# A change to a kernel

A Trainium2 kernel in raw Bass. Each change is traced through the code before it is run; then its result is given, and at the end why.

## The inputs

From the reference program:

~~~python
D_MODEL = 1024
BATCH = 1
SEQ = 256
DEPTH = 2
N_EVEN = (DEPTH + 1) // 2
N_ODD = DEPTH // 2
ROPE_THETA = 10000.0
NORM_EPS = 1e-6
MLA_HEADS = 8
MLA_Q_LORA = 384
MLA_KV_LORA = 256
MLA_NOPE = 64
MLA_ROPE = 32
MLA_V = 64
ATTN_Q_BLOCK = 128
MOBA_HEADS = 8
MOBA_HEAD_DIM = 64
MOBA_BLOCK = 256
MOBA_TOPK = 3
MOBA_Q_CHUNK = 32
MOBA_QKV = 3 * MOBA_HEADS * MOBA_HEAD_DIM
SPLIT_POINTS = (MLA_Q_LORA, MLA_Q_LORA + MLA_KV_LORA, MLA_Q_LORA + MLA_KV_LORA + MLA_ROPE)
D_IN_PROJ = MLA_Q_LORA + MLA_KV_LORA + MLA_ROPE + MOBA_QKV
D_MIX = MLA_HEADS * MLA_V + MOBA_HEADS * MOBA_HEAD_DIM
CONV_WIDTH = 31
PEER_HEADS = 8
PEER_N_KEYS = 128
PEER_N_EXPERTS = PEER_N_KEYS * PEER_N_KEYS
PEER_D_KEY = 256
PEER_D_HALF = PEER_D_KEY // 2
PEER_TOPK = 16
PEER_TOKEN_CHUNK = 128
kernel_name = "hybrid_mla_moba_conformer_peer"
~~~

The reference program's inputs, by name, type and shape:

~~~text
x: float32 [1, 256, 1024]
positions: int32 [1, 256]
norm_mix: float32 [2, 1024]
norm_ffn: float32 [2, 1024]
norm_final: float32 [1024]
attn_w_in: float32 [1, 1024, 2208]
mla_q_norm: float32 [1, 384]
mla_w_uq: float32 [1, 384, 768]
mla_kv_norm: float32 [1, 256]
mla_w_ukv: float32 [1, 256, 1024]
attn_w_out: float32 [1, 1024, 1024]
conv_w_in: float32 [1, 1024, 2048]
conv_b_in: float32 [1, 2048]
conv_w_dw: float32 [1, 31, 1024]
conv_b_dw: float32 [1, 1024]
conv_ln_g: float32 [1, 1024]
conv_ln_b: float32 [1, 1024]
conv_w_out: float32 [1, 1024, 1024]
conv_b_out: float32 [1, 1024]
peer_w_q: float32 [2, 1024, 2048]
peer_subkeys: float32 [2, 8, 2, 128, 128]
peer_u: float32 [2, 16384, 1024]
peer_v: float32 [2, 16384, 1024]
~~~

## The kernel

This version passes the check below. Parts that the changes do not touch are left out, as marked.

~~~python
from contextlib import ExitStack
import numpy as np
import concourse.bass as bass
from concourse import mybir
P = 128
SEQ, D = 256, 1024
TILES = SEQ // P
KD = D // P
LAYERS = 2
EPS = 1e-6
THETA = 10000.0
HEADS = 8
Q_LORA, KV_LORA, NOPE, ROPE, VD = 384, 256, 64, 32, 64
# ... lines 14 to 21 left out
TAPS = 31
KEYS, TOPK, HALF = 128, 16, 128
EXPERTS = KEYS * KEYS
NF = ROPE // 2 + HD // 2
PHASES = LAYERS * TILES
CHUNK = 512
# ... lines 28 to 41 left out
C_BIN = C_MIX + LAYERS * KD
C_BDW = C_BIN + 2 * KD
C_LNG = C_BDW + KD
C_LNB = C_LNG + KD
C_QN = C_LNB + KD
C_KVN = C_QN + Q_LORA // P
C_TAPS = C_KVN + KV_LORA // P
COLS = C_TAPS + KD * TAPS
# ... lines 50 to 53 left out
N_PROJ, N_NORM = 2 + len(PROJ_CHUNKS), 2
# ... lines 55 to 58 left out
J_W = J_OT2 + 2
N_MIX = J_W + 2
J_GLU, J_ACC, J_Z, J_CW = 2, 2 + KD, 4 + KD, 6 + KD
N_CONV = J_CW + 2
SECOND = 3000
PROJ_AT = [0, SECOND]
OUT_AT = SECOND + 4
MIX_AT = [N_PROJ, N_PROJ + J_OT + N_NORM + 2]
NORM_AT = [MIX_AT[0] + J_OT, MIX_AT[1] + N_MIX]
PROJ_JOB = [[2, 3, 4, 5, 6], [SECOND + 2, NORM_AT[0] + N_NORM, OUT_AT + KD, NORM_AT[0] + N_NORM + 1, SECOND + 3]]
WIN_AT = [3, 1, 0, 2]
CONV_AT = [NORM_AT[1] + N_NORM, NORM_AT[1] + 2 * N_NORM + N_CONV]
NORM_AT += [CONV_AT[0] + N_CONV, CONV_AT[1] + N_CONV]
BANKS = 3
PEER = 6000
# ... lines 74 to 82 stand in the diff
def rep_place(G):
    p, g = divmod(G, GROUPS)
    return 1 + p * (HEADS + GROUPS) + (HEADS + g if g else 0 if p == 0 else 2)
def t_job(H):
    return EARLY_T + head_place(H)
def s_job(H):
    return EARLY_S + head_place(H)
def rep_jobs(G):
    return EARLY_T + rep_place(G), EARLY_S + rep_place(G)
def head_no(H):
    return (H % HEADS + QUAD * (H < HEADS)) % HEADS
def bank_no(j):
    if j >= PEER:
        return BANKS + (j - PEER) // 1000
    return j % BANKS if j < SECOND else BANKS + (j - SECOND) % BANKS
def turn_no(j):
    if j >= PEER:
        return (j - PEER) % 1000
    return (j if j < SECOND else j - SECOND) // BANKS
HEAD_W = KD * 2 * HALF + 2 * KEYS
HEAD_A, HEAD_K = KD // 2 * 2 * HALF, KD * 2 * HALF
# ... lines 104 to 125 stand in the diff
    return NORM_SLOT[p - 1] + 3 + 4 * h
def build(nc, x_in, pos_in, cols_in, const_in, mask_in, w_in, w_uq, w_ukv, w_out, c_in, c_out, c_bout,
          heads_in, gains_in, table, out):
    f32, bf16, i32, u32 = mybir.dt.float32, mybir.dt.bfloat16, mybir.dt.int32, mybir.dt.uint32
    ALU, ACT, AX = mybir.AluOpType, mybir.ActivationFunctionType, mybir.AxisListType
    ctx = ExitStack()
    with ctx:
        def sb(name, words, dt=f32):
            return ctx.enter_context(nc.sbuf_tensor(name, [P, words], dt))
        def sem(name):
            return ctx.enter_context(nc.semaphore(name))
        ident = sb("ident", P)
        ident16 = sb("ident16", P, bf16)
        ident32 = sb("ident32", QT)
        rep = sb("rep", GROUPS * P)
# ... lines 141 to 143 left out
        cols = sb("cols", COLS)
        trig = sb("trig", TILES * 2 * NF)
        x = sb("x", TILES * D)
# ... lines 147 to 163 left out
        size = dict(uq=3 * NQ, ukv=2 * D, wout=KD * D, proj=TILES * D_IN, vmla=TILES * MOBA, qT=HEADS * P,
                    mqT=HEADS // 2 * P, kT=HEADS * SEQ, mkT=HEADS // 2 * SEQ, pp=4 * SEQ, o=D, sums=2 * ATTN_HEADS)
        conv_size = dict(cin=KD * 2 * D, cout=KD * CHUNK, uT=KD * (TAPS - 1 + SEQ), acc=D, v=D)
        arena = sb("arena", max(sum(size.values()), sum(conv_size.values())))
# ... lines 168 to 178 left out
        proj = [part["proj"][:, t * D_IN:(t + 1) * D_IN] for t in range(TILES)]
        vmla = [part["vmla"][:, t * MOBA:(t + 1) * MOBA] for t in range(TILES)]
# ... lines 181 to 186 left out
        pb = [part["pp"][:, i * SEQ:(i + 1) * SEQ] for i in range(2)]
        pT = [part["pp"][:, (2 + i) * SEQ:(3 + i) * SEQ].rearrange("p (k t) -> p k t", k=TILES) for i in range(2)]
        pb2 = part["pp"][:, 0:2 * SEQ]
        pT2 = part["pp"][:, 2 * SEQ:4 * SEQ]
        o = part["o"]
        qsb = o[:, 0:NQ]
        hT2_ = xnr[1].rearrange("p (k t) -> p k t", k=KD)
        hTs = [hT_, hT2_]
        cTs = [hT_, hT2_]
        cin = part["cin"].rearrange("p (j k n) -> p j k n", j=4, k=KD)
        kept = part["cin"][:, 0:(HEADS - 1) * HEAD_W]
        cout = part["cout"].rearrange("p (k n) -> p k n", k=KD)
        uT = part["uT"].rearrange("p (c t) -> p c t", c=KD)
        acc = part["acc"].rearrange("p (c t) -> p c t", c=KD)
# ... lines 201 to 207 stand in the diff
        cand = eq[:, 0:2 * KEYS]
        junk = eq[:, :].bitcast(bf16)
        top = sb("top", 2 * TOPK)
        topi = sb("topi", 2 * TOPK, u32)
        topf = sb("topf", 2 * TOPK)
        best = sb("best", TOPK)
        pos = sb("pos", TOPK, u32)
        pos2 = sb("pos2", 2 * TOPK, u32)
        sel = sb("sel", 2 * TOPK)
        idx = [sb(f"idx{i}", TOPK, u32) for i in range(2)]
        nbest = sb("nbest", 1)
        e_g = sb("e_g", TOPK)
        e_sum = sb("e_sum", 1)
        e_inv = sb("e_inv", 1)
# ... lines 222 to 227 left out
        posi = sb("posi", TILES, i32)
        posf = sb("posf", TILES)
        rnorm = sb("rnorm", TILES)
# ... lines 231 to 243 left out
        banks = [ctx.enter_context(nc.psum_tensor(f"bank{b}", [P, CHUNK], f32)) for b in range(BANKS)]
        banks += [qpsum, tpsum, spsum]
        def y_of(G, j):
            return ypsum[j * QT:(j + 1) * QT, G % 2 * CHUNK:G % 2 * CHUNK + DQ]
        ident_in, consts_in = sem("ident_in"), sem("consts_in")
        early_in = sem("early_in")
        x_loaded = [sem(f"x_loaded{t}") for t in range(TILES)]
        win_in = [sem(f"win_in{n}") for n in range(len(PROJ_CHUNKS))]
        uq_in, ukv_in, wout_in = sem("uq_in"), sem("ukv_in"), sem("wout_in")
        head_a_in, head_b_in, keys_in, kept_in = sem("head_a_in"), sem("head_b_in"), sem("keys_in"), sem("kept_in")
        gain_in = sem("gain_in")
        cin_in = [sem(f"cin_in{j}") for j in range(4)]
        cout_a_in, cout_b_in, cbias_in = sem("cout_a_in"), sem("cout_b_in"), sem("cbias_in")
        out_sent = sem("out_sent")
        bank_full = [sem(f"bank_full{b}") for b in range(2 * BANKS)]
        bank_free = [sem(f"bank_free{b}") for b in range(2 * BANKS)]
        dve_step, act_step = sem("dve_step"), sem("act_step")
        rnorm_ready, hn_ready, xn_ready = sem("rnorm_ready"), sem("hn_ready"), sem("xn_ready")
# ... lines 262 to 268 stand in the diff
        best_ready, exp_ready, gates_ready = sem("best_ready"), sem("exp_ready"), sem("gates_ready")
        dot_ready, wts_ready = sem("dot_ready"), sem("wts_ready")
        ring_free, settled = sem("ring_free"), sem("settled")
        row_in = [sem(f"row_in{b}") for b in range(RING)]
        y_taken, final_ready, id_ready = sem("y_taken"), sem("final_ready"), sem("id_ready")
        def full(eng, j):
            eng.wait_ge(bank_full[bank_no(j)], turn_no(j) + 1)
        def emptied(eng, j):
            eng.wait_ge(bank_free[bank_no(j)], turn_no(j) + 1)
        def bank_of(eng, j):
            if turn_no(j):
                eng.wait_ge(bank_free[bank_no(j)], turn_no(j))
            return banks[bank_no(j)]
        def held(eng, signal, count):
# ... lines 283 to 286 left out
        class Own:
            def __init__(self, eng, signal):
                self.eng, self.sem, self.n = eng, signal, 0
            def did(self, ins):
                ins.then_inc(self.sem, 1)
                self.n += 1
            def wait(self, back=0):
                self.eng.wait_ge(self.sem, self.n - back)
            def then(self, ins):
                self.did(ins)
                self.wait()
# ... lines 298 to 301 left out
        def _(sp):
# ... lines 303 to 310 left out
            def load_gain(p):
                n = min(p // TILES, LAYERS)
                sp.dma_start(xn, gains_in[n:n + 1, :].to_broadcast([P, D])).then_inc(gain_in, 16)
            def load_early(s, i):
                at_ = s * HEAD_W + i * W2
                sp.dma_start(early_q[s][i], heads_in[0][:, at_:at_ + W2]).then_inc(early_in, 16)
            def load_early_keys(s):
                sp.dma_start(early_keys[s], heads_in[0][:, s * HEAD_W + HEAD_K:(s + 1) * HEAD_W]).then_inc(early_in, 16)
            def load_head(H):
                layer, h = H // (TILES * HEADS), head_no(H)
                if H:
                    sp.wait_ge(head_taken, H)
                else:
                    full(sp, EARLY_Q)
                sp.dma_start(head[:, 0:HEAD_A], heads_in[layer][:, h * HEAD_W:h * HEAD_W + HEAD_A]).then_inc(head_a_in, 16)
                if H:
                    full(sp, q_job(H - 1))
                sp.dma_start(head[:, HEAD_A:HEAD_K], heads_in[layer][:, h * HEAD_W + HEAD_A:h * HEAD_W + HEAD_K]).then_inc(head_b_in, 16)
                full(sp, s_job(H - 1) if H else EARLY_S)
                sp.dma_start(head[:, HEAD_K:HEAD_W], heads_in[layer][:, h * HEAD_W + HEAD_K:(h + 1) * HEAD_W]).then_inc(keys_in, 16)
            def load_conv_out(n):
                t, i = (0, n) if n < 2 else (1, 1)
                at_ = out_half(t, i) * CHUNK * KD
# ... lines 334 to 336 left out
                sp.dma_start(part["cout"][:, 0:m], c_out[:, at_:at_ + m]).then_inc(cout_a_in, 16)
                if n:
                    full(sp, CONV_AT[n - 1] + J_CW)
                sp.dma_start(part["cout"][:, m:2 * m], c_out[:, at_ + m:at_ + 2 * m]).then_inc(cout_b_in, 16)
            def load_conv_bias(t):
                full(sp, CONV_AT[t] + J_ACC)
                full(sp, CONV_AT[t] + J_ACC + 1)
# ... lines 344 to 348 left out
            full(sp, PROJ_JOB[1][0])
# ... lines 350 to 352 left out
            full(sp, PROJ_JOB[1][4])
            load_gain(0)
            full(sp, MIX_AT[0] + J_HEAD + 3 * (HEADS - 1))
# ... lines 356 to 359 left out
            for p in range(PHASES):
                if p == 2:
                    full(sp, CONV_AT[1] + J_GLU + KD - 1)
# ... lines 363 to 365 left out
                full(sp, rep_jobs(p * GROUPS + 3)[1])
                load_gain(p + 1)
                if p == 0:
                    sp.wait_ge(x_mixed, TILES)
# ... lines 370 to 379 left out
            for t in range(TILES):
                sp.wait_ge(final_ready, t + 1)
                sp.dma_start(out[t * P:(t + 1) * P, :], xt(t)).then_inc(out_sent, 16)
            sp.wait_ge(out_sent, 16 * TILES)
        @block.gpsimd
        def _(pool):
            pool.sem_inc(ring_free, RING)
            for n in range(ALL_SLOTS):
# ... lines 388 to 391 left out
                if n < RING:
                    c = WIN_AT.index(n // 2)
                    if n % 2 == 0:
                        full(pool, PROJ_JOB[1][c])
# ... lines 396 to 401 left out
        def _(pe):
            def mm(o_, l, r, start, stop, **kw):
                return nc.tensor.matmul(o_, l, r, start=start, stop=stop, **kw)
            def transposes(j, srcs, rows_=P):
                bank = bank_of(pe, j)
                for i, s in enumerate(srcs):
                    last = nc.tensor.transpose(bank[0:rows_, i * P:(i + 1) * P], s, ident[:, :])
                last.then_inc(bank_full[bank_no(j)], 1)
# ... lines 410 to 412 left out
            def gemm(j, lhs, rhs, width, half=None):
                bank = banks[bank_no(j)] if half == 1 else bank_of(pe, j)
                n = len(lhs)
                for k in range(n // 2 if half == 1 else 0, n // 2 if half == 0 else n):
                    last = mm(bank[:, 0:width], lhs[k], rhs[k], k == 0, k == n - 1)
                if half != 0:
                    last.then_inc(bank_full[bank_no(j)], 1)
# ... lines 420 to 423 left out
            def project(t, c, ks=range(KD)):
# ... lines 425 to 431 left out
                bank = bank_of(pe, j) if ks[0] == 0 else banks[bank_no(j)]
                for k in ks:
                    last = mm(bank[:, 0:w], hTs[t][:, k, :], win_[c][:, k, :], k == 0, k == KD - 1)
                if ks[-1] == KD - 1:
                    last.then_inc(bank_full[bank_no(j)], 1)
# ... lines 437 to 440 left out
            def add_output(k):
# ... lines 442 to 444 left out
                for half in range(2):
                    last = mm(ypsum[:, half * CHUNK:(half + 1) * CHUNK], hT_[:, k, :], wout[:, k, half * CHUNK:(half + 1) * CHUNK],
# ... lines 447 to 449 left out
            def fill(a):
                if a < 2:
                    project(1, 4, range(4 * a, 4 * a + 4))
                if a - 1 in OUT_HEADS:
                    add_output(OUT_HEADS.index(a - 1))
                if a in OUT_HEADS:
                    turn_output(OUT_HEADS.index(a))
# ... lines 457 to 485 left out
            def scores(t, a):
# ... lines 487 to 490 left out
                bank = bank_of(pe, j)
                mm(bank[:, 0:W], ident16[:, :], mask16[:, SEQ - W:SEQ], True, False)
# ... lines 493 to 497 left out
                mm(bank[:, 0:W], l, r, False, True).then_inc(bank_full[bank_no(j)], 1)
# ... lines 499 to 508 left out
            def scores2(q):
# ... lines 510 to 513 left out
                bank = bank_of(pe, j)
                for i, a in enumerate(PAIR_HEADS[q]):
                    mm(bank[:, i * SEQ:(i + 1) * SEQ], ident16[:, :], mask16[:, :], True, False)
# ... lines 517 to 521 left out
                    last = mm(bank[:, i * SEQ:(i + 1) * SEQ], l, r, False, True)
                last.then_inc(bank_full[bank_no(j)], 1)
            def turn_weights2(q):
                j = MIX_AT[1] + J_HEAD + 3 * q
                emptied(pe, j)
                transposes(j + 1, [pb2[:, i * P:(i + 1) * P] for i in range(2 * TILES)])
            def weigh_values2(q):
                j = MIX_AT[1] + J_HEAD + 3 * q
                emptied(pe, j + 1)
                bank = bank_of(pe, j + 2)
                for i, a in enumerate(PAIR_HEADS[q]):
                    for s in range(TILES):
                        val = vmla[s][:, a * VD:(a + 1) * VD] if a < HEADS else \
                            proj[s][:, OFF_MV + (a - HEADS) * HD:OFF_MV + (a - HEADS + 1) * HD]
                        last = mm(bank[:, i * VD:(i + 1) * VD], pT2[:, (i * TILES + s) * P:(i * TILES + s + 1) * P], val,
                                  s == 0, s == TILES - 1)
                last.then_inc(bank_full[bank_no(j + 2)], 1)
            def turn_outputs(t):
                pe.wait_ge(o_ready, 1)
                turn_over(MIX_AT[t] + J_OT2, o)
            def mix_out(t, i, half=None):
                if i == 0 and half != 1:
                    emptied(pe, MIX_AT[t] + J_OT2)
                    emptied(pe, MIX_AT[t] + J_OT2 + 1)
# ... lines 546 to 554 stand in the diff
                    pe.wait_ge(cin_in[c // 2], 16)
                bank = bank_of(pe, j) if g == 0 else banks[bank_no(j)]
                cs = g * 256 + (c % 2) * P
                for k in range(KD):
# ... lines 559 to 575 stand in the diff
                    emptied(pe, CONV_AT[t] + J_Z + 1)
                pe.wait_ge(cout_b_in if half else cout_a_in, 16 * (t + i + 1))
                last = gemm(CONV_AT[t] + J_CW + i, [hT_[:, k, :] for k in range(KD)], [cout[:, k, :] for k in range(KD)], CHUNK, half)
                if half == 0:
                    last.then_inc(cout_taken, 1)
            def beside_attention(s):
                for h in range(QUAD, HEADS):
                    heads_at(h, s - rest_slot(0, h))
                if s == 3:
                    latents(1)
                if s in (6, 7):
                    queries(1, s - 6)
                if s in (10, 11):
                    keys_values(1, s - 10)
                if s == 15:
# ... lines 591 to 595 left out
                for q, S in enumerate(PAIR_SLOT):
                    if s == S:
                        scores2(q)
                    if s == S + 3:
                        turn_weights2(q)
                    if s == S + 5:
                        weigh_values2(q)
                if s == 79:
                    turn_outputs(1)
                if s in (82, 83, 84, 85):
                    mix_out(1, (s - 82) // 2, (s - 82) % 2)
            def beside_conv(t, s):
                if s == 4:
                    pe.wait_ge(hn_ready, t + 1)
                    turn_over(CONV_AT[t], v)
# ... lines 611 to 621 stand in the diff
                    turn_over(CONV_AT[t] + J_Z, v)
                if s in (85, 86):
                    conv_out(t, 0, s - 85)
                if s in (90, 91):
                    conv_out(t, 1, s - 90)
            def turn_input(p):
                pe.wait_ge(xn_ready, p + 1)
                turn_over(NORM_AT[p], xn)
            def replicate(G):
                for j, half in zip(rep_jobs(G), range(2)):
                    bank = bank_of(pe, j)
                    g = G % GROUPS
                    mm(bank[:, :], rep[:, g * P:(g + 1) * P], xn[:, half * CHUNK:(half + 1) * CHUNK], True, True)\
                        .then_inc(bank_full[bank_no(j)], 1)
            def early_heads():
                bank = bank_of(pe, EARLY_Q)
                pe.wait_ge(early_in, 16 * QUAD * (KD // 2 + 1))
                for k in range(KD):
                    for s in range(QUAD):
                        last = mm(bank[s * QT:(s + 1) * QT, 0:2 * HALF], xnT[:, k, 0:QT],
                                  early_q[s][k // 2][:, k % 2 * 2 * HALF:(k % 2 + 1) * 2 * HALF],
                                  k == 0, k == KD - 1, skip_group_check=True)
                last.then_inc(bank_full[bank_no(EARLY_Q)], 1)
                emptied(pe, EARLY_Q)
                transposes(EARLY_T, [q_t[:, c * HALF:(c + 1) * HALF] for c in range(2)])
                emptied(pe, EARLY_T)
                bank = bank_of(pe, EARLY_S)
                for c in range(2):
                    for s in range(QUAD):
                        last = mm(bank[s * QT:(s + 1) * QT, c * KEYS:(c + 1) * KEYS], q_T[:, c * P + s * QT:c * P + (s + 1) * QT],
                                  early_keys[s][:, c * KEYS:(c + 1) * KEYS], True, True, skip_group_check=True)
                last.then_inc(bank_full[bank_no(EARLY_S)], 1)
            def head_queries(H):
# ... lines 655 to 658 left out
                bank = bank_of(pe, q_job(H))
# ... lines 660 to 664 left out
                for k in range(KD):
                    if streamed and k == KD // 2:
                        pe.wait_ge(head_b_in, (H + 1) * 16)
                    at_ = (h - 1) * HEAD_W + k * 2 * HALF
                    last = mm(bank[:, 0:2 * HALF], xnT[:, k, :], wq_[:, k, :] if streamed else kept[:, at_:at_ + 2 * HALF],
# ... lines 670 to 672 left out
                last.then_inc(bank_full[bank_no(q_job(H))], 1)
# ... lines 674 to 676 left out
            def head_scores(H):
                p, h = divmod(H, HEADS)
                emptied(pe, t_job(H))
                bank = bank_of(pe, s_job(H))
                at_ = (h - 1) * HEAD_W + HEAD_K
# ... lines 682 to 684 left out
                keys = skT if streamed else kept[:, at_:at_ + 2 * KEYS]
                for c in range(2):
                    last = mm(bank[:, c * KEYS:(c + 1) * KEYS], q_T[:, c * P:(c + 1) * P], keys[:, c * KEYS:(c + 1) * KEYS], True, True)
                last.then_inc(bank_full[bank_no(s_job(H))], 1)
            def seed(G):
                g, t = G % GROUPS, G // GROUPS % TILES
                held(pe, y_taken, G - 1)
                for j in range(QUAD):
                    mm(y_of(G, j), ident[:, g * QT:(g + 1) * QT], xt(t)[:, j * DQ:(j + 1) * DQ], True, False, skip_group_check=True)
            def add_slot(n):
# ... lines 695 to 697 left out
                for j in range(QUAD):
                    last = mm(y_of(G, j), w, row(b)[:, D + j * DQ:D + (j + 1) * DQ], False, n % GROUP_SLOTS == GROUP_SLOTS - 1,
# ... lines 700 to 756 left out
            for n in range(ALL_SLOTS):
# ... lines 758 to 767 left out
                for g, at_ in REP_SLOTS.items():
                    if s == at_:
# ... lines 770 to 773 left out
        def _(act):
            own = Own(act, act_step)
            def run(out_, in_, func=ACT.Copy, **kw):
                return nc.scalar.activation(out_, in_, func, **kw)
            def free(j, ins):
                ins.then_inc(bank_free[bank_no(j)], 1)
            def take(j, out_, n=CHUNK, rows_=P, **kw):
                full(act, j)
                free(j, run(out_, banks[bank_no(j)][0:rows_, 0:n], **kw))
            def take_scaled(j, dst, k0, count, col):
                full(act, j)
                for i in range(count):
                    last = run(dst[:, k0 + i, :], banks[bank_no(j)][:, i * P:(i + 1) * P], scale=cols[:, col + i:col + i + 1])
                free(j, last)
# ... lines 788 to 790 left out
            def project(t, c):
                n, w = PROJ_CHUNKS[c]
                act.wait_ge(rnorm_ready, t + 1)
                take(PROJ_JOB[t][c], proj[t][:, n:n + w], w, scale=rnorm[:, t:t + 1])
# ... lines 795 to 805 left out
            def keys_values(t, i):
                j = MIX_AT[t] + J_KV + i
                if i == 0:
                    full(act, j)
                    free(j, run(kfull[:, :, 0:NOPE], banks[bank_no(j)][:, :].rearrange("p (h d) -> p h d", h=HEADS)))
                else:
                    take(j, vmla[t])
            def turned_keys(j, dst, rows_):
                full(act, j)
                free(j, run(dst, banks[bank_no(j)][0:rows_, :].rearrange("p (h t) -> p h t", h=4)))
            def turn_queries(t):
                for i in range(2):
                    take(MIX_AT[t] + J_QT + i, qT[0:QK, 4 * i:4 * i + 4, :].rearrange("p h t -> p (h t)"), rows_=QK, scale=QK ** -0.5)
# ... lines 819 to 821 left out
            def turn_moba(t):
                take(MIX_AT[t] + J_MQT, mqT[:, :, :].rearrange("p h t -> p (h t)"), scale=HD ** -0.5)
                turned_keys(MIX_AT[t] + J_MKT, mkT[:, :, t * P:(t + 1) * P], P)
            def exponentials(t, a):
                j, W = MIX_AT[t] + J_HEAD + 3 * a, (t + 1) * P
                act.wait_ge(max_ready, t * ATTN_HEADS + a + 1)
                if a >= 2:
                    emptied(act, j - 5)
                free(j, run(pb[a % 2][:, 0:W], banks[bank_no(j)][:, 0:W], ACT.Exp,
                            bias=nmax[:, a % 2:a % 2 + 1], accum_out=rows[:, a:a + 1]))
            def exponentials2(q):
                j = MIX_AT[1] + J_HEAD + 3 * q
                act.wait_ge(max_ready, ATTN_HEADS + q + 1)
                if q:
                    full(act, j - 2)
                for i in range(2):
                    last = run(pb2[:, i * SEQ:(i + 1) * SEQ], banks[bank_no(j)][:, i * SEQ:(i + 1) * SEQ], ACT.Exp,
                               bias=nmax[:, i:i + 1], accum_out=rows[:, 2 * q + i:2 * q + i + 1])
                free(j, last)
# ... lines 841 to 868 stand in the diff
                for k in range(4):
                    c = 4 * i + k
                    last = run(hT_[:, c, :], banks[bank_no(j)][:, k * P:(k + 1) * P], ACT.Silu,
                               scale=cols[:, C_LNG + c:C_LNG + c + 1], bias=cols[:, C_LNB + c:C_LNB + c + 1])
                free(j, last)
            def beside_attention(s):
                for h in range(QUAD, HEADS):
                    heads_at(h, s - rest_slot(0, h))
                if s == 5:
                    latents(1)
                if s in (8, 9):
                    queries(1, s - 8)
                if s in (12, 13):
                    keys_values(1, s - 12)
                if s == 17:
                    turn_queries(1)
                if s == 19:
                    turn_keys(1)
                if s == 21:
                    turn_moba(1)
                for q, S in enumerate(PAIR_SLOT):
                    if s == S + 2:
                        exponentials2(q)
                if s == 81:
                    turn_outputs(1)
            def beside_conv(t, s):
                J = CONV_AT[t]
                if s == 6:
                    for i in range(2):
                        take_scaled(J + i, hT_, 4 * i, 4, C_MIX + KD + 4 * i)
# ... lines 899 to 908 stand in the diff
                if s == 85:
                    for i in range(2):
                        silu(t, i)
            def turn_input(p):
                for i in range(2):
                    take(NORM_AT[p] + i, xnT[:, 4 * i:4 * i + 4, :].rearrange("p k t -> p (k t)"))
            def replicate(G):
                held(act, dot_ready, (G - 1) * GROUP_SLOTS)
                for j, half in zip(rep_jobs(G), range(2)):
                    take(j, xnr[G % 2][:, half * CHUNK:(half + 1) * CHUNK])
            def head_queries(H):
                take(q_job(H), q_t, 2 * HALF)
            def head_turn(H):
                take(t_job(H), q_T, 2 * P)
            def head_scores(H):
# ... lines 924 to 927 left out
                full(act, j)
                for g in range(p == 0 and hq == 0, GROUPS):
                    last = run(scores_of(g * PER_GROUP + hq, slice(i * QT, (i + 1) * QT)), banks[bank_no(j)][g * QT:(g + 1) * QT, 0:2 * KEYS])
                free(j, last)
            def peer_exp(R):
                act.wait_ge(best_ready, R + 1)
                held(act, gates_ready, 2 * R)
                run(e_g[:, :], best[:, :], ACT.Exp, bias=nbest[:, 0:1], accum_out=e_sum[:, 0:1]).then_inc(exp_ready, 1)
            def weigh_slot(n):
                R, k = divmod(n, TOPK)
                act.wait_ge(dot_ready, n + 1)
                own.then(run(gel[:, k:k + 1], dot[:, k:k + 1], ACT.Gelu))
# ... lines 940 to 945 left out
                run(wts[:, n % WTS * QT:(n % WTS + 1) * QT], gident[:, k * QT:(k + 1) * QT], scale=gel[:, k:k + 1]).then_inc(wts_ready, 1)
            def take_group(G):
                g, t = G % GROUPS, G // GROUPS % TILES
                act.wait_ge(ring_free, RING + min((G + 1) * GROUP_SLOTS + 1, ALL_SLOTS))
                for j in range(QUAD):
                    last = run(xt(t)[g * QT:(g + 1) * QT, j * DQ:(j + 1) * DQ], y_of(G, j))
# ... lines 952 to 967 left out
            for dst, src in ((ident[:, :], const_in[:, K_ID:K_ID + P]), (cols[:, :], cols_in[:, :])):
# ... lines 969 to 978 left out
            run(trig[:, :], trig[:, :], ACT.Sin).then_inc(id_ready, 1)
# ... lines 980 to 990 left out
            for a in range(ATTN_HEADS):
# ... lines 992 to 994 left out
                if a - 1 in OUT_HEADS:
                    output_block(OUT_HEADS.index(a - 1))
# ... lines 997 to 999 left out
            take(EARLY_Q, q_t, 2 * HALF)
# ... lines 1001 to 1012 left out
            for n in range(ALL_SLOTS):
# ... lines 1014 to 1026 left out
                for g, at_ in REP_SLOTS.items():
                    if s == at_ + 2:
# ... lines 1029 to 1033 left out
        def _(dve):
            own = Own(dve, dve_step)
            V = nc.vector
            def free(j, ins):
                ins.then_inc(bank_free[bank_no(j)], 1)
            def power(var, w, y, tmp):
                yi, vi = y.bitcast(i32), var.bitcast(i32)
                own.then(V.tensor_scalar(smalli[:, 0:w], vi, 1, None, ALU.logical_shift_right))
                own.then(V.tensor_scalar(yi, smalli[:, 0:w], -1.0, float(0x5f3759df), ALU.mult, ALU.add))
                for _ in range(3):
                    own.then(V.scalar_tensor_tensor(out=tmp, in0=y, scalar=-0.5, in1=y, op0=ALU.mult, op1=ALU.mult))
                    own.then(V.tensor_tensor(tmp, tmp, var, ALU.mult))
                    own.then(V.scalar_tensor_tensor(out=y, in0=tmp, scalar=1.5, in1=y, op0=ALU.add, op1=ALU.mult))
            def mean_square(src, n, c, to=junk):
                own.then(V.tensor_tensor_reduce(out=to[:, 0:n], in0=src, in1=src, scale=1.0, scalar=0.0,
                                                op0=ALU.mult, op1=ALU.add, accum_out=small[:, c:c + 1]))
                own.then(V.tensor_scalar(small[:, c:c + 1], small[:, c:c + 1], 1.0 / n, EPS, ALU.mult, ALU.add))
# ... lines 1051 to 1059 left out
            def rotate(src, heads, half, t, f0):
# ... lines 1061 to 1064 left out
                own.did(V.tensor_tensor(a, x1, s, ALU.mult))
                own.then(V.tensor_tensor(b, x2, s, ALU.mult))
                own.did(V.tensor_tensor(x1, x1, c, ALU.mult))
                own.then(V.tensor_tensor(x2, x2, c, ALU.mult))
                own.did(V.tensor_tensor(x1, x1, b, ALU.subtract))
                own.then(V.tensor_tensor(x2, x2, a, ALU.add))
            def latents(t):
# ... lines 1072 to 1076 left out
                V.tensor_scalar(proj[t][:, 0:Q_LORA], proj[t][:, 0:Q_LORA], small[:, 2:3], None, ALU.mult)
                V.tensor_scalar(proj[t][:, OFF_KV:OFF_ROPE], proj[t][:, OFF_KV:OFF_ROPE], small[:, 3:4], None, ALU.mult)\
# ... lines 1079 to 1094 left out
            def maximum(t, a):
                j = MIX_AT[t] + J_HEAD + 3 * a
                full(dve, j)
                V.tensor_reduce(nmax[:, a % 2:a % 2 + 1], banks[bank_no(j)][:, 0:(t + 1) * P], AX.X, ALU.max, negate=True)\
                 .then_inc(max_ready, 1)
            def turn_weights(t, a):
                j = MIX_AT[t] + J_HEAD + 3 * a + 1
                full(dve, j)
                if a == 0:
                    emptied(dve, MIX_AT[t] + J_KT + 1)
                free(j, V.tensor_copy(pT[a % 2][:, 0:t + 1, :].rearrange("p s t -> p (s t)"), banks[bank_no(j)][:, 0:(t + 1) * P]))
            def normalise(t, a):
                j = MIX_AT[t] + J_HEAD + 3 * a + 2
                own.then(V.reciprocal(rinv[:, a:a + 1], rows[:, a:a + 1]))
                full(dve, j)
                free(j, V.tensor_scalar(o[:, a * VD:(a + 1) * VD], banks[bank_no(j)][:, 0:VD], rinv[:, a:a + 1], None, ALU.mult))
            def maximum2(q):
                j = MIX_AT[1] + J_HEAD + 3 * q
                full(dve, j)
                V.tensor_reduce(nmax, banks[bank_no(j)][:, :].rearrange("p (h t) -> p h t", h=2), AX.X, ALU.max, negate=True)\
                 .then_inc(max_ready, 1)
            def turn_weights2(q):
                j = MIX_AT[1] + J_HEAD + 3 * q + 1
                full(dve, j)
                free(j, V.tensor_copy(pT2, banks[bank_no(j)][:, :]))
            def normalise2(q):
                j = MIX_AT[1] + J_HEAD + 3 * q + 2
                own.then(V.reciprocal(rinv[:, 2 * q:2 * q + 2], rows[:, 2 * q:2 * q + 2]))
                full(dve, j)
                a, b = PAIR_HEADS[q]
                free(j, V.tensor_tensor(o.rearrange("p (h d) -> p h d", h=ATTN_HEADS)[:, a:b + 1:b - a, :],
                                        banks[bank_no(j)][:, 0:2 * VD].rearrange("p (h d) -> p h d", h=2),
                                        rinv[:, 2 * q:2 * q + 2].unsqueeze(2).to_broadcast([P, 2, VD]), ALU.mult))
                if q == PAIRS - 1:
                    emptied(dve, j)
                    dve.sem_inc(o_ready, 1)
            def mix_out(t, i):
                j = MIX_AT[t] + J_W + i
                full(dve, j)
                xs = xt(t)[:, i * CHUNK:(i + 1) * CHUNK]
                free(j, V.tensor_tensor(xs, xs, banks[bank_no(j)][:, :], ALU.add))
                if i == 1:
                    emptied(dve, j - 1)
                    emptied(dve, j)
                    dve.sem_inc(x_mixed, 1)
            def conv_norm_in(t):
                dve.wait_ge(y_taken, (t + 1) * GROUPS)
                r = rms(xt(t), D)
# ... lines 1143 to 1162 stand in the diff
            def taps_done():
                own.wait()
                dve.sem_inc(acc_ready, 1)
            def conv_norm(t):
                J = CONV_AT[t]
                for i in range(2):
                    emptied(dve, J + J_ACC + i)
                    own.did(V.bn_stats(small[:, 0:6] if i == 0 else small[:, 6:12], v[:, i * CHUNK:(i + 1) * CHUNK]))
                own.wait()
                own.then(V.bn_aggr(small[:, 12:14], small[:, 0:12]))
                own.then(V.tensor_scalar(small[:, 0:1], small[:, 13:14], EPS, None, ALU.add))
                power(small[:, 0:1], 1, small[:, 2:3], small[:, 4:5])
                V.tensor_scalar(v, v, small[:, 12:13], small[:, 2:3], ALU.subtract, ALU.mult).then_inc(z_ready, 1)
            def conv_out(t, i):
                j = CONV_AT[t] + J_CW + i
                full(dve, j)
                n = out_half(t, i) * CHUNK
                xs = xt(t)[:, n:n + CHUNK]
                free(j, V.tensor_tensor(xs, xs, banks[bank_no(j)][:, :], ALU.add))
                emptied(dve, j)
                dve.wait_ge(cbias_in, 16 * (t + 1))
                V.tensor_tensor(xs, xs, cbias[:, n:n + CHUNK], ALU.add).then_inc(half_done, 1)
                dve.wait_ge(half_done, 2 * t + i + 1)
            def route(R, part_):
                p, r = divmod(R, ROUNDS)
                layer = p // TILES
# ... lines 1189 to 1192 left out
                if part_ == 0:
# ... lines 1194 to 1200 left out
                    for c in range(2):
                        own.wait(1)
# ... lines 1203 to 1205 left out
                    own.wait()
                if part_ == 1:
# ... lines 1208 to 1210 left out
                    for c in range(2):
                        own.wait(1)
                        settle(dve)
                        own.did(V.max_index(topi_[:, c, 8:16], top_[:, c, 8:16], sc2_[:, c, :]))
                    own.wait()
                    own.did(V.tensor_scalar(topf_[:, 0, :], topi_[:, 0, :], float(layer * KEYS), None, ALU.add))
                    own.did(V.tensor_copy(topf_[:, 1, :], topi_[:, 1, :]))
                if part_ == 2:
                    own.then(V.tensor_tensor(cand.rearrange("p (a b) -> p a b", a=TOPK),
                                             top_[:, 0, :].unsqueeze(2).to_broadcast([P, TOPK, TOPK]),
                                             top_[:, 1, :].unsqueeze(1).to_broadcast([P, TOPK, TOPK]), ALU.add))
                    settle(dve)
                    own.then(V.max(best[:, 0:8], cand))
                    settle(dve)
                    own.did(V.max_index(pos[:, 0:8], best[:, 0:8], cand))
                    own.then(V.match_replace(sc, best[:, 0:8], cand, low))
                if part_ == 3:
                    settle(dve)
                    own.then(V.max(best[:, 8:16], sc))
                    settle(dve)
                    own.did(V.max_index(pos[:, 8:16], best[:, 8:16], sc))
                    V.tensor_scalar(nbest[:, :], best[:, 0:1], -1.0, None, ALU.mult).then_inc(best_ready, 1)
                    own.wait()
                    own.did(V.tensor_scalar(pos2[:, 0:TOPK], pos[:, :], 4, None, ALU.logical_shift_right))
                    own.then(V.tensor_scalar(pos2[:, TOPK:2 * TOPK], pos[:, :], TOPK - 1, None, ALU.bitwise_and))
                eq_ = eq[:, :].rearrange("p (c k a) -> p (c k) a", c=2, k=TOPK)
                eq4 = eq[:, :].rearrange("p (c k a) -> p c k a", c=2, k=TOPK)
                if part_ == 4:
                    own.then(V.tensor_tensor(eq_, pos2[:, :].unsqueeze(2).to_broadcast([P, 2 * TOPK, TOPK]),
                                             iota16[:, :].unsqueeze(1).to_broadcast([P, 2 * TOPK, TOPK]), ALU.is_equal))
                    own.then(V.tensor_tensor(eq4, eq4, topf_.unsqueeze(2).to_broadcast([P, 2, TOPK, TOPK]), ALU.mult))
                    own.then(V.tensor_reduce(sel[:, :], eq_, AX.X, ALU.add))
                if part_ == 5:
                    V.scalar_tensor_tensor(out=idx[R % 2][:, :], in0=sel[:, 0:TOPK], scalar=float(KEYS),
                                           in1=sel[:, TOPK:2 * TOPK], op0=ALU.mult, op1=ALU.add).then_inc(routed, 1)
            def gates(R, half):
                if half == 0:
                    dve.wait_ge(exp_ready, R + 1)
                    own.then(V.reciprocal(e_inv[:, :], e_sum[:, :]))
# ... lines 1250 to 1252 left out
                V.scalar_tensor_tensor(
# ... lines 1254 to 1256 left out
                    op0=ALU.mult, op1=ALU.mult).then_inc(gates_ready, 1)
            def dots(n):
# ... lines 1259 to 1264 left out
                V.tensor_tensor_reduce(out=u, in0=xnr[G % 2], in1=u, scale=1.0, scalar=0.0,
                                       op0=ALU.mult, op1=ALU.add, accum_out=dot[:, k:k + 1]).then_inc(dot_ready, 1)
            def peer_start(p):
                r = rms(xt(p % TILES), D)
                dve.wait_ge(gain_in, 16 * (p + 1))
                V.scalar_tensor_tensor(out=xn, in0=xt(p % TILES), scalar=r, in1=xn, op0=ALU.mult, op1=ALU.mult)\
# ... lines 1271 to 1292 left out
            def beside_conv(t, s):
                if s == 2:
                    conv_norm_in(t)
                for i, S in enumerate(GLU_SLOT):
                    if s == S + 6:
                        glu(t, i)
                for c, k in dve_taps(s):
                    tap(t, c, k)
                if s == TAPS_TO:
                    taps_done()
                if s == TAPS_TO + 4:
# ... lines 1304 to 1308 left out
            def final(t):
                dve.wait_ge(y_taken, PHASES * GROUPS - (TILES - 1 - t) * GROUPS)
                r = rms(xt(t), D)
                dve.wait_ge(gain_in, 16 * (PHASES + 1))
                V.scalar_tensor_tensor(out=xt(t), in0=xt(t), scalar=r, in1=xn, op0=ALU.mult, op1=ALU.mult)\
# ... lines 1314 to 1317 left out
            own.did(V.tensor_scalar(cols[:, C_BIN + KD:C_BIN + 2 * KD], cols[:, C_BIN + KD:C_BIN + 2 * KD], 0.5, None, ALU.mult))
            dve.wait_ge(consts_in, 5 * 16)
            own.did(V.tensor_copy(mask16[:, :], eq[:, 0:SEQ]))
            own.wait()
            V.tensor_copy(ident16[:, :], ident[:, :]).then_inc(id_ready, 1)
            own.did(V.tensor_copy(rep[:, :].rearrange("p (g s t) -> p g s t", g=GROUPS, s=QUAD),
                                  ident[:, :].rearrange("p (g t) -> p g t", g=GROUPS).unsqueeze(2).to_broadcast([P, GROUPS, QUAD, QT])))
            own.then(V.tensor_copy(posf[:, :], posi[:, :]))
# ... lines 1326 to 1330 left out
            for t in range(TILES):
                for c in range(2):
                    own.did(V.tensor_scalar(ang[:, c * NF:(c + 1) * NF], inv[:, :], posf[:, t:t + 1], None, ALU.mult))
                own.wait()
                for c, quarter in ((0, 0.25), (1, 0.0)):
                    s = slice(c * NF, (c + 1) * NF)
                    own.then(V.tensor_scalar(turns[:, s], ang[:, s], float(1 / (2 * np.pi)), quarter, ALU.mult, ALU.add))
                    own.then(V.tensor_scalar(turns[:, s], turns[:, s], magic, -magic, ALU.add, ALU.add))
                    for part_ in (C1, C2, C3):
                        own.then(V.scalar_tensor_tensor(out=ang[:, s], in0=turns[:, s], scalar=-part_, in1=ang[:, s], op0=ALU.mult, op1=ALU.add))
                    if c == 0:
                        own.then(V.tensor_scalar(ang[:, s], ang[:, s], float(np.pi / 2), None, ALU.add))
                own.then(V.tensor_scalar(trig[:, t * 2 * NF:(t + 1) * 2 * NF], ang, 3.1415925, -3.1415925, ALU.min, ALU.max))
# ... lines 1344 to 1356 left out
            V.tensor_tensor(xt(0), xt(0), ypsum[:, :], ALU.add).then_inc(x_mixed, 1)
# ... lines 1358 to 1383 left out
def kernel(**inputs):
# ... lines 1385 to 1391 left out
    taps = a["conv_w_dw"][0].reshape(TAPS, KD, P).transpose(2, 1, 0).reshape(P, KD * TAPS)
    cols = np.concatenate([split(a["norm_mix"]), split(a["conv_b_in"]), split(a["conv_b_dw"]), split(a["conv_ln_g"]),
# ... lines 1394 to 1398 left out
    mask = np.concatenate([np.zeros((P, P), f), np.triu(np.full((P, P), -1e30, f), 1)], axis=1)
# ... lines 1400 to 1403 left out
    arrays = {
        "x": a["x"].reshape(SEQ, D),
        "positions": np.ascontiguousarray(a["positions"].reshape(TILES, P).T),
        "cols": cols, "const": const, "mask": mask,
# ... lines 1408 to 1422 left out
~~~

## The check

Each version is built for the chip and then run in the instruction-level simulator with its race detector on. The run must end, and the outputs must be finite and agree with the reference within bounds. A version can fail by a data race, a semaphore race, a deadlock, NaN or inf, wrong values, a read of memory that it has not written, or a refusal by the build. The simulator fills memory that was never written with NaN and refuses most reads of bytes that still belong to an earlier tile.

## Change 1, to the kernel above

~~~diff
--- before.py
+++ after.py
@@ -74,9 +74,8 @@
 Q_BANK, T_BANK, S_BANK = PEER, PEER + 1000, PEER + 2000
 Q_TURN0, T_TURN0, S_TURN0 = 5, 4, 4
 EARLY_Q, EARLY_T, EARLY_S = Q_BANK + Q_TURN0, T_BANK + T_TURN0, S_BANK + S_TURN0
-TAPS_JOB = [EARLY_Q + 1 + t + (t + 2) * HEADS for t in range(TILES)]
 def q_job(H):
-    return EARLY_Q + 1 + H + sum(H >= (t + 2) * HEADS for t in range(TILES))
+    return EARLY_Q + 1 + H
 def head_place(H):
     p, h = divmod(H, HEADS)
     return 1 + p * (HEADS + GROUPS) + (h + 1 if p == 0 or h >= 2 else h)
@@ -104,22 +103,15 @@
 OUT_HEADS = [2, 4, 6, 8, 10, 12, 14]
 PAIR_HEADS = [(0, 1), (2, 3), (4, 5), (6, 7), (8, 10), (9, 11), (12, 14), (13, 15)]
 PAIR_SLOT = [22 + 7 * q for q in range(PAIRS)]
-GLU_ORDER = [0, 1, 2, 6, 7, 3, 4, 5]
 GLU_SLOT = [6 + 4 * i for i in range(KD)]
 TAPS_FROM, TAPS_TO = 21, 78
-DVE_TAPS = [(c, k) for three in ((0, 1, 2), (3, 4, 5)) for k in range(TAPS) for c in three]
-PE_TAPS = [(c, k) for c in (6, 7) for k in range(TAPS)]
-PE_TAPS_FROM, PE_TAPS_TO = 29, 75
-DIAGS = 4
+TAP_LIST = [(c, k) for four in range(0, KD, 4) for k in range(TAPS) for c in range(four, four + 4)]
 REP_SLOTS = {1: 24, 2: 40, 3: 70}
 NORM_SLOT = [90, 95, 95]
 FINAL_SLOT = 82
 def dve_taps(s):
     m = TAPS_TO - TAPS_FROM
-    return DVE_TAPS[(s - TAPS_FROM) * len(DVE_TAPS) // m:(s - TAPS_FROM + 1) * len(DVE_TAPS) // m] if TAPS_FROM <= s < TAPS_TO else []
-def pe_taps(s):
-    m = PE_TAPS_TO - PE_TAPS_FROM
-    return range((s - PE_TAPS_FROM) * len(PE_TAPS) // m, (s - PE_TAPS_FROM + 1) * len(PE_TAPS) // m) if PE_TAPS_FROM <= s < PE_TAPS_TO else ()
+    return TAP_LIST[(s - TAPS_FROM) * len(TAP_LIST) // m:(s - TAPS_FROM + 1) * len(TAP_LIST) // m] if TAPS_FROM <= s < TAPS_TO else []
 def rest_slot(p, h):
     return 1 + 4 * (h - QUAD)
 def head_slot(p, h):
@@ -201,7 +193,6 @@
         cbias = part["acc"]
         v = part["v"]
         sig = [v[:, i * P:(i + 1) * P] for i in range(2)]
-        diag = [v[:, (2 + i) * P:(3 + i) * P] for i in range(DIAGS)]
         qq = sb("qq", 4 * P)
         q_t, q_T = qq[:, 0:2 * P], qq[:, 2 * P:4 * P]
         eq = sb("eq", 4 * P)
@@ -262,7 +253,6 @@
         cn_ready, rope_ready, qpe_ready = sem("cn_ready"), sem("rope_ready"), sem("qpe_ready")
         max_ready, out_ready = sem("max_ready"), sem("out_ready")
         o_ready, x_mixed = sem("o_ready"), sem("x_mixed")
-        tap_ready, tap_used = sem("tap_ready"), sem("tap_used")
         sig_ready, acc_ready, z_ready, half_done = sem("sig_ready"), sem("acc_ready"), sem("z_ready"), sem("half_done")
         head_taken, cout_taken = sem("head_taken"), sem("cout_taken")
         routed = sem("routed")
@@ -546,9 +536,9 @@
                     pe.wait_ge(wout_in, 16)
                 gemm(MIX_AT[t] + J_W + i, [hT_[:, k, :] for k in range(KD)],
                      [wout[:, k, i * CHUNK:(i + 1) * CHUNK] for k in range(KD)], CHUNK, half)
-            def glu(t, i, g):
-                j, c = CONV_AT[t] + J_GLU + i, GLU_ORDER[i]
-                if i == 0 and g == 0:
+            def glu(t, c, g):
+                j = CONV_AT[t] + J_GLU + c
+                if c == 0 and g == 0:
                     emptied(pe, CONV_AT[t])
                     emptied(pe, CONV_AT[t] + 1)
                 if t == 0 and g == 0:
@@ -559,17 +549,6 @@
                     last = mm(bank[:, g * P:(g + 1) * P], cin[:, c // 2, k, cs:cs + P], hT_[:, k, :], k == 0, k == KD - 1)
                 if g == 1:
                     last.then_inc(bank_full[bank_no(j)], 1)
-            def tap(t, i):
-                c, k = PE_TAPS[i]
-                bank = banks[bank_no(TAPS_JOB[t])]
-                if i == 0:
-                    bank_of(pe, TAPS_JOB[t])
-                if k == 0:
-                    emptied(pe, CONV_AT[t] + J_GLU + GLU_ORDER.index(c))
-                pe.wait_ge(tap_ready, t * len(PE_TAPS) + i + 1)
-                last = mm(bank[:, i // TAPS * P:(i // TAPS + 1) * P], diag[i % DIAGS], uT[:, c, k + t * P:k + (t + 1) * P],
-                          k == 0, k == TAPS - 1)
-                last.then_inc(tap_used if i < len(PE_TAPS) - 1 else bank_full[bank_no(TAPS_JOB[t])], 1)
             def conv_out(t, i, half):
                 if half == 0 and i == 0:
                     emptied(pe, CONV_AT[t] + J_Z)
@@ -611,11 +590,8 @@
                 for i, S in enumerate(GLU_SLOT):
                     if s in (S, S + 2):
                         glu(t, i, (s - S) // 2)
-                for i in pe_taps(s - 1):
-                    tap(t, i)
                 if s == TAPS_TO:
                     pe.wait_ge(acc_ready, t + 1)
-                    emptied(pe, TAPS_JOB[t])
                     turn_over(CONV_AT[t] + J_ACC, part["acc"])
                 if s == 83:
                     pe.wait_ge(z_ready, t + 1)
@@ -841,28 +817,14 @@
             def turn_outputs(t):
                 for i in range(2):
                     take(MIX_AT[t] + J_OT2 + i, hT[:, i * CHUNK:(i + 1) * CHUNK])
-            def glu(t, i):
-                j, c = CONV_AT[t] + J_GLU + i, GLU_ORDER[i]
+            def glu(t, c):
+                j = CONV_AT[t] + J_GLU + c
                 full(act, j)
-                if i >= 2:
+                if c >= 2:
                     emptied(act, j - 2)
-                own.then(run(sig[i % 2], banks[bank_no(j)][:, P:2 * P], ACT.Tanh, scale=0.5,
+                own.then(run(sig[c % 2], banks[bank_no(j)][:, P:2 * P], ACT.Tanh, scale=0.5,
                              bias=cols[:, C_BIN + KD + c:C_BIN + KD + c + 1]))
-                run(sig[i % 2], sig[i % 2], scale=0.5, bias=0.5).then_inc(sig_ready, 1)
-            def tap_diagonal(t, i):
-                c, k = PE_TAPS[i]
-                if i >= DIAGS:
-                    act.wait_ge(tap_used, t * (len(PE_TAPS) - 1) + i - DIAGS + 1)
-                at_ = C_TAPS + c * TAPS + k
-                run(diag[i % DIAGS], ident[:, :], scale=cols[:, at_:at_ + 1]).then_inc(tap_ready, 1)
-            def take_taps(t):
-                j = TAPS_JOB[t]
-                full(act, j)
-                for i in range(2):
-                    c = PE_TAPS[i * TAPS][0]
-                    last = run(acc[:, c, :], banks[bank_no(j)][:, i * P:(i + 1) * P], ACT.Identity,
-                               bias=cols[:, C_BDW + c:C_BDW + c + 1])
-                free(j, last)
+                run(sig[c % 2], sig[c % 2], scale=0.5, bias=0.5).then_inc(sig_ready, 1)
             def silu(t, i):
                 j = CONV_AT[t] + J_Z + i
                 full(act, j)
@@ -899,10 +861,6 @@
                 for i, S in enumerate(GLU_SLOT):
                     if s == S + 4:
                         glu(t, i)
-                for i in pe_taps(s):
-                    tap_diagonal(t, i)
-                if s == PE_TAPS_TO + 2:
-                    take_taps(t)
                 if s == TAPS_TO + 2:
                     for i in range(2):
                         take(J + J_ACC + i, v[:, i * CHUNK:(i + 1) * CHUNK])
@@ -1143,20 +1101,20 @@
                 V.tensor_scalar(v, xt(t), r, None, ALU.mult).then_inc(hn_ready, 1)
                 if t == 0:
                     own.did(V.memset(uT[:, :, 0:TAPS - 1], 0.0))
-            def glu(t, i):
-                j, c = CONV_AT[t] + J_GLU + i, GLU_ORDER[i]
-                dve.wait_ge(sig_ready, t * KD + i + 1)
+            def glu(t, c):
+                j = CONV_AT[t] + J_GLU + c
+                dve.wait_ge(sig_ready, t * KD + c + 1)
                 full(dve, j)
                 free(j, V.scalar_tensor_tensor(out=uT[:, c, TAPS - 1 + t * P:TAPS - 1 + (t + 1) * P],
                                                in0=banks[bank_no(j)][:, 0:P], scalar=cols[:, C_BIN + c:C_BIN + c + 1],
-                                               in1=sig[i % 2], op0=ALU.add, op1=ALU.mult))
+                                               in1=sig[c % 2], op0=ALU.add, op1=ALU.mult))
             def tap(t, c, k):
                 if k == 0:
-                    emptied(dve, CONV_AT[t] + J_GLU + GLU_ORDER.index(c))
+                    emptied(dve, CONV_AT[t] + J_GLU + c)
                     own.did(V.tensor_scalar(acc[:, c, :], uT[:, c, t * P:(t + 1) * P], cols[:, C_TAPS + c * TAPS:C_TAPS + c * TAPS + 1],
                                             cols[:, C_BDW + c:C_BDW + c + 1], ALU.mult, ALU.add))
                     return
-                own.wait(2)
+                own.wait(3)
                 own.did(V.scalar_tensor_tensor(
                     out=acc[:, c, :], in0=uT[:, c, k + t * P:k + (t + 1) * P],
                     scalar=cols[:, C_TAPS + c * TAPS + k:C_TAPS + c * TAPS + k + 1], in1=acc[:, c, :], op0=ALU.mult, op1=ALU.add))
~~~

### Trace

**Step 1. The hunks in order.**
1. `TAPS_JOB` goes. `q_job(H)` becomes `EARLY_Q + 1 + H`. This touches the Q bank's turns.
2. `GLU_ORDER`, `DVE_TAPS`, `PE_TAPS`, `DIAGS` and `pe_taps` go. `TAP_LIST` holds 8 × 31 = 248 taps in two groups of four channel blocks. `GLU_SLOT` and `TAPS_FROM, TAPS_TO = 21, 78` stay.
3. The `diag` views of `v` go.
4. The semaphores `tap_ready` and `tap_used` go.
5. PE `glu` takes `c` as the job index.
6. PE `tap` goes.
7. PE `beside_conv` loses its taps and `emptied(pe, TAPS_JOB[t])`.
8. ACT `glu` uses `c`. `tap_diagonal` and `take_taps` go, with their calls.
9. DVE `glu` uses `c`. `tap` waits on job `J_GLU + c`, and `own.wait(2)` becomes `own.wait(3)`.

**Step 2. Q bank turns.** Does dropping a job leave a hole in the count? `turn_no(j)` for the Q bank is `(j - PEER) % 1000`, so EARLY_Q is turn 5 and q_job(0) is turn 6. Before, q_job(15) was turn 21, TAPS_JOB[0] = EARLY_Q + 1 + 0 + 16 was turn 22 and q_job(16) was turn 23. Now q_job(16) is turn 22. The full of TAPS_JOB came from PE's last tap and its free from `take_taps`, and both are gone. Each remaining Q job still has one full, from `last.then_inc(bank_full[bank_no(q_job(H))], 1)`, and one free, from `take(q_job(H), q_t, 2 * HALF)`. The sequence stays dense.

**Step 3. Removed semaphores and their waits.** `tap_ready` was waited on only in PE `tap`, and `tap_used` only in `tap_diagonal`. Both functions are removed, and so are both printed call loops over `pe_taps`. `emptied(pe, TAPS_JOB[t])` guarded the ACT-written blocks 6 and 7 of `acc`. Those blocks now come from DVE, so `acc_ready` has to cover them. `taps_done` does `own.wait()` before `dve.sem_inc(acc_ready, 1)`, and it is called at `s == TAPS_TO`, after the last tap slot, 77. All eight blocks are therefore complete when PE passes `pe.wait_ge(acc_ready, t + 1)`.

**Step 4. The accumulator chain under `own.wait(3)`.** Does the wait cover the previous tap of the same channel block? In TAP_LIST the order is (0,0), (1,0), (2,0), (3,0), (0,1). With those four as own-counts n-3, n-2, n-1 and n, tap (0,1) waits for `dve_step` to reach n-3, which is the completion of (0,0). In a middle trip, (2,15) waits for the count of (2,14), four places back. In the last trip, (7,30) waits for (7,29). The group change (3,30), (4,0) enters a `k == 0` branch that overwrites a block no earlier tap touched. Other counted DVE work in between only raises n, so the wait gets stricter. The Trainium skill's Vector engine page warns that DRAIN does not make a same-engine read after write safe, and this wait supplies the semaphore that it asks for.

**Step 5. GLU order on the three engines.** Job `J_GLU + c` now carries channel block c everywhere. PE writes at slots S and S + 2, ACT reads at S + 4 and DVE reads at S + 6, where S = 6 + 4i. `sig[c % 2]` is reused two jobs later, behind `emptied(act, j - 2)`. The weight guard uses `cin_in[c // 2]`, which matches `cin[:, c // 2, ...]`. With i = c the three engines agree.

**Step 6. Slots of the taps against slots of the GLU.** Is each block of `uT` produced before the DVE stream asks for it? DVE runs `glu(t, i)` at `if s == S + 6:`, which gives these slots:
- c = 0 at 12, c = 1 at 16, c = 2 at 20, c = 3 at 24;
- c = 4 at 28, c = 5 at 32, c = 6 at 36, c = 7 at 40.

The taps start at slot 21, with m = 57. At s = 21, `dve_taps` takes indices 0 * 248 // 57 = 0 up to 1 * 248 // 57 = 4. That slice is (0,0), (1,0), (2,0), (3,0). At s = 22 the indices run from 4 to 496 // 57 = 8.

Tap (3,0) at slot 21 executes `emptied(dve, CONV_AT[t] + J_GLU + c)` with c = 3. That is a wait on `bank_free[bank_no(j)]` for `turn_no(j) + 1`. The only printed increment for this job is `free(j, V.scalar_tensor_tensor(...))` in DVE `glu(t, 3)`, which the DVE stream issues at slot 24, three slots later.

In the earlier version the first group was blocks 0, 1 and 2, with the last GLU at slot 20, so the wait was already behind its increment. The fourth block breaks that margin.

**Step 7. Can anything else meet that wait?** Jobs below SECOND use bank j % 3 and turn j // 3, with one free per job. Before job j's free, the count for its bank stands at most at turn_no(j). The next user of the bank, j + 3, would have to be freed, but PE's `bank_of` for it waits on `bank_free` at turn_no(j) + 1, the same missing increment. No later job can supply it.

Vector queues are strict FIFO, so DVE's slot 24 work cannot overtake the wait at slot 21. Within one slot the glu loop comes before the taps, but slots 21 and 24 differ. The driving loop over slots is partly left out. `beside_conv(t, s)` is keyed on s, and the passing scheme of 12, 16, 20 then 21 fits only an increasing s.

**Step 8. The second group.** Blocks 4 to 7 start at index 124. Slot 49 covers indices 28 * 248 // 57 = 121 to 29 * 248 // 57 = 126, so it includes (4,0), well after glu 7 at slot 40. This group closes without trouble, though the stream never gets that far.

**Step 9. Other engines at the stall.** PE and ACT can finish their part of job `J_GLU + 3`. DVE then holds, so the `dots` work of later slots never issues. ACT waits on `dot_ready` in `weigh_slot`, and the pipeline stops.

**Step 10. Weighing.** The accumulator distance, the Q turns, the dropped semaphores and the GLU indexing all hold. The one fault is certain on every schedule. In the first convolution pass, DVE at slot 21 waits for the free of GLU job 3, which only its own slot 24 instruction posts. The forecast is that DVE waits on itself for ever and the run ends in a deadlock, before any values can be compared.

Verdict before the run: it deadlocks (chance of passing: 3 in 100).

### Result

The version deadlocked.

~~~text
DeadlockException: Deadlock detected!
simulate(): machine quiescent with 26 timeline(s) still parked — deadlock:
  Core 0: ACT waits for DVE, DVE waits for ACT.
  Core 0: ACT is stuck at I-8552 (Activation, kernel.py:753): dot_ready (Sem160) is 150 and must be >= 151. DVE I-15870 (ISA, kernel.py:1223) would add 1, but comes 2 instructions after I-12356, where DVE is stuck; 361 more instructions would add 
~~~

## Trying a fix

Step 6 found it: tap (3,0) at slot 21 needs GLU job 3's free from slot 24. That stalls DVE at I-12356, two instructions before I-15870 would raise dot_ready from 150 to ACT's 151. The message is cut. Taps must start after slot 24.

~~~diff
--- before.py
+++ after.py
@@ -105,5 +105,5 @@
 PAIR_SLOT = [22 + 7 * q for q in range(PAIRS)]
 GLU_SLOT = [6 + 4 * i for i in range(KD)]
-TAPS_FROM, TAPS_TO = 21, 78
+TAPS_FROM, TAPS_TO = 25, 78
 TAP_LIST = [(c, k) for four in range(0, KD, 4) for k in range(TAPS) for c in range(four, four + 4)]
 REP_SLOTS = {1: 24, 2: 40, 3: 70}
~~~

GLU 3 is issued at slot 24, before the first taps at 25. Index 124 now falls in slot 51, after GLU 7 at 40, and index 248 still ends at slot 77. The 53 slots carry at most five taps each, and `own.wait(3)` is unaffected. The remaining risks are a left-out line keyed on the old start and a second fault hidden behind the stall; both seem small. Chance of passing: 88 in 100.

The patched version passed the check.

The pass confirms that the late start removes the stall and that no second fault lay behind it in the simulator; no chip ran the patched version. It is a cure: the waits stay and the order of issue changes. All 248 taps are still issued, none of them in slots 21 to 24. "Taps must start after slot 24" is too strict: `beside_conv` runs its GLU loop before its taps, so a start at 24 would do by the code. Placing the stuck instruction at tap (3,0) rests on the code and on the pass of the patch, since the message prints no slot. Its summary also says "DVE waits for ACT", not that DVE waits for itself, and the cut message does not show the semaphore of that wait; in the printed code only DVE frees a GLU job.

## Why change 1 failed

The deciding rule comes from the code, with the strict FIFO that the Trainium skill's PSUM page gives for VectorE queues: a wait cannot be met by an instruction behind it on its own queue. Before the change the first group was blocks 0, 1 and 2, and the last of them was freed at slot 20, one slot ahead of the taps. A chip would hang too (not run).

The trace in hindsight. Step 6 decided it, and its arithmetic recounts correctly; Step 7 rightly excludes any other increment.

Step 9's "PE and ACT can finish their part of job `J_GLU + 3`" rests on left-out loop lines. ACT issues that part at slot 22. If a phase has 128 slots (its constants are left out), `dot_ready` 150 is 128 + 22, so ACT likely parked in slot 22 and may not have reached that part. The stall does not need it. Step 7 also rested on the partly left-out loop for the order of slots, which the same sum supports.

The patched version keeps `own.wait(3)`, the dense Q turns and the removed semaphores, so in the simulator those doubts close.

To carry over. When a change regroups work in a hand-scheduled slot stream, compute for the first trip of the new group the slot of each wait and the slot of the increment it needs. On one in-order queue the increment must be issued first.
